# A change to a kernel

A Trainium2 kernel in raw Bass. Each change is traced through the code before it is run; then its result is given, and at the end why.

## The inputs

From the reference program:

~~~python
D_MODEL = 1024
BATCH = 1
SEQ = 256
DEPTH = 2
HEAD_DIM = 64
MOBA_HEADS = 8
SWA_HEADS = 8
SWA_KV_HEADS = 2
MOBA_WIDTH = MOBA_HEADS * HEAD_DIM
SWA_WIDTH = SWA_HEADS * HEAD_DIM
SWA_KV_WIDTH = SWA_KV_HEADS * HEAD_DIM
MIX_WIDTH = MOBA_WIDTH + SWA_WIDTH
IN_WIDTH = 3 * MOBA_WIDTH + SWA_WIDTH + 2 * SWA_KV_WIDTH
MOBA_BLOCK = 256
MOBA_TOPK = 3
MOBA_Q_CHUNK = 32
SWA_WINDOW = 128
D_FF = -(-8 * D_MODEL // (3 * 256)) * 256
ROPE_THETA = 10000.0
EPS = 1e-6
NEG_INF = -1e30
SPLIT_OFFSETS = [MOBA_WIDTH, 2 * MOBA_WIDTH, 3 * MOBA_WIDTH,
                 3 * MOBA_WIDTH + SWA_WIDTH, 3 * MOBA_WIDTH + SWA_WIDTH + SWA_KV_WIDTH]
kernel_name = "hymba_moba_swa_sink_sandwich_trunk"
_drawn_inputs = setup_inputs
def setup_inputs(seed: int = 0) -> dict:
    key = jax.random.key(seed)
    ks = jax.random.split(key, 16)
    f32 = jnp.float32
    def nrm(k, shape, scale):
        return jax.random.normal(k, shape, f32) * scale
    def gain(k, width):
        return 1.0 + 0.05 * jax.random.normal(k, (DEPTH, width), f32)
    return {
        "x": jax.random.normal(ks[0], (BATCH, SEQ, D_MODEL), f32),
        "w_in": nrm(ks[1], (DEPTH, D_MODEL, IN_WIDTH), D_MODEL ** -0.5),
        "b_in": nrm(ks[2], (DEPTH, IN_WIDTH), 0.02),
        "w_out": nrm(ks[3], (DEPTH, MIX_WIDTH, D_MODEL), MIX_WIDTH ** -0.5),
        "g_attn_pre": gain(ks[4], D_MODEL),
        "g_attn_post": gain(ks[5], D_MODEL),
        "g_moba_out": gain(ks[6], MOBA_WIDTH),
        "g_swa_out": gain(ks[7], SWA_WIDTH),
        "attn_sinks": nrm(ks[8], (DEPTH, SWA_HEADS), 0.5),
        "g_ffn_pre": gain(ks[9], D_MODEL),
        "g_ffn_post": gain(ks[10], D_MODEL),
        "w_gate": nrm(ks[11], (DEPTH, D_MODEL, D_FF), D_MODEL ** -0.5),
        "w_up": nrm(ks[12], (DEPTH, D_MODEL, D_FF), D_MODEL ** -0.5),
        "w_down": nrm(ks[13], (DEPTH, D_FF, D_MODEL), D_FF ** -0.5),
    }
def setup_inputs(seed=0):
    import zlib
    import numpy as np
    out = dict(_drawn_inputs(seed))
    spreads = {}
    factors = {'attn_sinks': 3.348}
    for name, (base, spread) in spreads.items():
        noise = np.random.default_rng([zlib.crc32(name.encode()), seed]).standard_normal(out[name].shape)
        drawn = base * np.exp(spread * noise) if base else spread * noise
        out[name] = __import__('jax').numpy.asarray(drawn.astype(out[name].dtype))
    for name, factor in factors.items():
        out[name] = (out[name] * factor).astype(out[name].dtype)
    return out
~~~

## The kernel

This version passes the check below. Parts that the changes do not touch are left out, as marked.

~~~python
from contextlib import ExitStack
import concourse.bass as bass
from concourse import mybir
F32 = mybir.dt.float32
F32R = mybir.dt.float32r
BF16 = mybir.dt.bfloat16
ACT = mybir.ActivationFunctionType
ALU = mybir.AluOpType
AX = mybir.AxisListType
P = 128
D = 1024
T = 2
SEQ = P * T
HEAD = 64
# ... lines 15 to 19 left out
BANK = 512
# ... lines 21 to 23 left out
MOBA, SWA = 0, 1
# ... lines 25 to 37 left out
KF_OWN = 20
# ... lines 39 to 41 left out
EARLY = {0: ((0, 2), (2, 4), (4, 8)), 1: ((0, 2), (2, 4))}
# ... lines 43 to 47 left out
def before(b, slots=SLOTS):
# ... lines 49 to 68 left out
        self.at = {n: i for i, n in enumerate(self.names)}
# ... lines 70 to 76 left out
    def done(self, L, name):
        return L * self.n + self.at[name] + 1
HOLDS = [[] for _ in range(8)]
# ... lines 80 to 98 left out
HOLDS[6] += [("ht", 0, 0, 0), ("qk", 0, 0), ("qk", 1, 0), ("qk", 0, 1), ("qk", 1, 1), ("qk", 2, 0), ("qk", 2, 1),
             ("qk", 3, 0), ("qk", 3, 1), ("mix", SWA, 0), ("mix", SWA, 1), ("mix", MOBA, 0), ("mix", MOBA, 1),
             ("ht", 1, 0, 0)]
HOLDS[7] += [("ht", 0, 1, 0), ("pv", SWA, 0), ("pv", SWA, 1), ("pv", MOBA, 0), ("pv", MOBA, 1), ("ht", 1, 1, 0)]
BANK_OF = {name: b for b in range(8) for name in HOLDS[b]}
def trunk(nc, x_in, b_in, g_attn_pre, g_attn_post, g_moba, g_swa, sinks_in,
          g_ffn_pre, g_ffn_post, w_blocks, cos_in, sin_in, xT_first_in, xT_second_in, out):
    depth = b_in.shape[0]
    with ExitStack() as ctx:
        def sb(name, shape, dt=F32):
            return ctx.enter_context(nc.sbuf_tensor(name, shape, dt))
        def sem(name):
            return ctx.enter_context(nc.semaphore(name))
        x = sb("x", [P, T, D])
        actT = {s: sb("actT_" + s, [P, D // P, SEQ], F32R) for s in "hl"}
        fT = {s: sb("fT_" + s, [P, KF_OWN, SEQ], F32R) for s in "hl"}
        raw = sb("raw", [P, RAW, BLOCK])
        w = {s: sb("w_" + s, [P, SLOTS, BLOCK], F32R) for s in "hl"}
# ... lines 117 to 120 left out
        work = sb("work", [P, 11, BANK])
        stage = work[:, 0, :]
        roped = {(ci, t): work[:, 1 + (T * ci + t - T) % 3, :] for ci in range(1, 4) for t in range(T)}
        probs = work[:, 4:6, :]
        probsT = work[:, 6:8, :]
        o = [work[:, 8 + t, :] for t in range(T)]
        roped.update({(0, t): o[t][:, 0:KV] for t in range(T)})
        rope_tmp = work[:, 10, :]
        y = [work[:, 0:2, :], work[:, 4:6, :]]
        work_row = work[:].rearrange("p a n -> p (a n)")
        xT_row = [work_row[:, 4 * BANK - D // P:4 * BANK + D], work_row[:, 4 * BANK + D:4 * BANK + 2 * D]]
        xT = [work_row[:, 4 * BANK + t * D:4 * BANK + (t + 1) * D].rearrange("p (k n) -> p k n", n=P) for t in range(T)]
        gT = work_row[:, 4 * BANK - D // P:4 * BANK]
        still = work[:, 9, :].bitcast(BF16)
        silu = [work[:, 6 + t, :] for t in range(T)]
        f = [work[:, 8 + t, :] for t in range(T)]
        squares = [work[:, 2 + t, :] for t in range(T)]
        crossed = [work[:, 4 + t, :] for t in range(T)]
# ... lines 139 to 143 left out
        cos = sb("cos", [P, T, HEAD // 2])
        sin = sb("sin", [P, T, HEAD // 2])
# ... lines 146 to 156 left out
        junk = [[silu[t].bitcast(BF16) for t in range(T)], [rope_tmp.bitcast(BF16)] * T]
        bank = [ctx.enter_context(nc.psum_tensor(f"bank{b}", [P, BANK], F32)) for b in range(8)]
        x_in_done = [sem(f"x_in_done{t}") for t in range(T)]
        xT_in_done = [sem(f"xT_in_done{t}") for t in range(T)]
        still_ready = sem("still_ready")
        part_in = {(b, p): sem(f"part_in{b}_{p}") for b in EARLY for p in range(len(EARLY[b]) - 1)}
# ... lines 163 to 179 left out
        full = [sem(f"full{b}") for b in range(8)]
# ... lines 181 to 184 left out
        squares_x = sem("squares_x")
# ... lines 186 to 203 left out
        dve_step = sem("dve_step")
        HELD = [Order(names) for names in HOLDS]
        RAW_IN = [Order([b for b in range(NB) if slot(b, RAW) == n]) for n in range(RAW)]
        USED = Order([b for b in range(NB) if not completes(b, T - 1)])
        tiles = [(ph, t) for ph in range(2) for t in range(T)]
        X_READY, ROWS, SQ_X, R_X, R_Y = (Order(tiles) for _ in range(5))
        SQ_Y = Order([(ph, t, c) for ph, t in tiles for c in range(2)])
# ... lines 211 to 219 stand in the diff
        SINK_ARG, SINK_EXP = Order([0, 1]), Order([0, 1])
        HIT = Order([("ht", 0, 0, 0), ("ht", 0, 0, 1), ("ht", 0, 1, 0), ("ht", 0, 1, 1), ("mix", SWA, 0),
                     ("mix", SWA, 1), ("mix", MOBA, 0), ("mix", MOBA, 1), ("ht", 1, 0, 0), ("ht", 1, 0, 1),
                     ("ht", 1, 1, 0), ("ht", 1, 1, 1)])
        F_PARTS = Order([(c, t) for c in range(FFN_CHUNKS) for t in range(T)])
        def transposed(name):
            if name[0] == "ht":
                return actT, 4 * name[3], 4, name[2]
            if name[0] == "mix":
# ... lines 229 to 241 left out
        def early_cols(b, p):
            n = BLOCKS[b][4]
            return slice(EARLY[b][p][0] * n, EARLY[b][p][1] * n)
        def tokens(t):
            return slice(t * P, (t + 1) * P)
# ... lines 247 to 250 left out
        def _(sp):
            def place_free(sem, count):
                sp.wait_ge(sem, count)
                sp.sem_inc(places_free, 1)
            def load_block(L, b, wait=True):
                r = slot(b, RAW)
                if wait:
                    place_free(lo_ready, L * NB + before(b, RAW) + 1)
                sp.dma_start(raw[:, r, :], w_blocks[L, b]).then_inc(raw_in[r], 16)
            def load_bias(L, ci):
                col, n = PROJ_COLS[ci]
                sp.dma_start(bias[:, ci % 2, 0:n], broadcast(b_in[L, col:col + n], n)).then_inc(bias_in[ci % 2], 16)
            def load_sinks(L):
                sp.dma_start(sinks[:].rearrange("p j i -> p (j i)"), broadcast(sinks_in[L], HEADS)
                             ).then_inc(sinks_loaded, 16)
            def projected(L, ci, t):
                name = ("proj", ci, t)
                place_free(drained[BANK_OF[name]], HELD[BANK_OF[name]].done(L, name) + 1)
            def load_part(b, p):
# ... lines 270 to 285 stand in the diff
                for b in range(RAW + 1, NB):
                    load_block(L, b)
                    if b == 6:
                        place_free(rows_ready, ROWS.done(L, (0, 1)))
                        sp.dma_start(gain_a[:, 0:GROUP], broadcast(g_moba[L], GROUP)).then_inc(gain_a_in, 16)
                        sp.dma_start(gain_a[:, GROUP:D], broadcast(g_swa[L], GROUP)).then_inc(gain_a_in, 16)
                        sp.dma_start(gain_b[:], broadcast(g_attn_post[L], D)).then_inc(gain_b_in, 16)
# ... lines 293 to 301 left out
                    if b == 15:
                        projected(L, 4, 1)
                        sp.dma_start(gain_ffn, broadcast(g_ffn_pre[L], D)).then_inc(gain_ffn_in, 16)
                    if b == 24:
                        place_free(x_ready, X_READY.done(L, (0, 1)))
                        sp.dma_start(gain_b[:], broadcast(g_ffn_post[L], D)).then_inc(gain_b_in, 16)
                if L < depth - 1:
                    following = L + 1
                    place_free(rows_ready, ROWS.done(L, (1, 1)))
                    sp.dma_start(gain_a[:], broadcast(g_attn_pre[following], D)).then_inc(gain_a_in, 16)
# ... lines 312 to 314 left out
                    for b in range(RAW + 1):
                        load_block(following, b)
            sp.wait_ge(x_ready, X_READY.done(depth - 1, (1, 0)))
            sp.dma_start(out[0, tokens(0), :], x[:, 0, :]).then_inc(out_done, 16)
            for c in range(2):
                sp.wait_ge(half_ready, c + 1)
                cols = slice(c * BANK, (c + 1) * BANK)
                sp.dma_start(out[0, tokens(1), cols], x[:, 1, cols]).then_inc(out_done, 16)
            sp.wait_ge(out_done, 16 * 3)
        @block.gpsimd
        def _(pool):
# ... lines 326 to 328 left out
            for t in range(T):
                for half in range(2):
                    b = BANK_OF["ht", 0, t, half]
                    HELD[b].tick(("ht", 0, t, half))
                    pool.sem_inc(full[b], 1)
# ... lines 334 to 352 left out
            def link(L, ins):
                n_step[0] += 1
                ins.then_inc(pool_step, 1)
                pool.wait_ge(pool_step, n_step[0])
            def rms_x(L, ph, t):
                pool.wait_ge(squares_x, SQ_X.done(L, (ph, t)))
                nc.gpsimd.tensor_tensor(ss_x[:, t:t + 1], ss_x[:, t:t + 1], eps, ALU.add).then_inc(eps_added, 1)
                pool.wait_ge(eps_added, R_X.done(L, (ph, t)))
                nc.gpsimd.tensor_tensor(rstd_x[:, t:t + 1], ss_x[:, t:t + 1], minus_half, ALU.pow
                                        ).then_inc(rstd_x_ready, 1)
                R_X.tick((ph, t))
            def rms_y(L, ph, t):
                pool.wait_ge(squares_y, SQ_Y.done(L, (ph, t, 0)))
                link(L, nc.gpsimd.tensor_tensor(ss_y[:, t, 0:1], ss_y[:, t, 0:1], eps, ALU.add))
                pool.wait_ge(squares_y, SQ_Y.done(L, (ph, t, 1)))
# ... lines 368 to 370 left out
                R_Y.tick((ph, t))
            def rms_o(L, g, t):
                b = BANK_OF["pv", g, t]
                pool.wait_ge(drained[b], HELD[b].done(L, ("pv", g, t)) + 1)
# ... lines 375 to 378 left out
            def exchange(L, c, t):
# ... lines 380 to 383 left out
                for i in range(4):
                    for j in range(4):
                        ins = nc.gpsimd.tensor_copy(crossed[t][32 * j:32 * j + 32, i * n:(i + 1) * n],
                                                    squares[t][32 * i:32 * i + 32, j * n:(j + 1) * n])
                ins.then_inc(crossed_in[t], 1)
# ... lines 389 to 411 left out
        def _(act):
            def hi(L, b, wait=True):
                r = slot(b, RAW)
                act.wait_ge(raw_in[r], RAW_IN[r].done(L, b) * 16)
                last = before(b)
                if last < 0 and completes(last % NB, T - 1):
                    pass
                elif completes(last % NB, T - 1):
                    name = completes(last, T - 1)[-1]
                    act.wait_ge(full[BANK_OF[name]], HELD[BANK_OF[name]].done(L, name))
                elif wait:
                    act.wait_ge(block_used, USED.done(L, last % NB) + (USED.n if last >= 0 else 0))
                nc.scalar.activation(w["h"][:, slot(b), :], raw[:, r, :], ACT.Copy).then_inc(hi_ready, 1)
            def hi_early(b, p):
                cols = early_cols(b, p)
                act.wait_ge(part_in.get((b, p), raw_in[b]), 16)
                nc.scalar.activation(w["h"][:, b, cols], raw[:, b, cols], ACT.Copy
                                     ).then_inc(hi_part.get((b, p), hi_ready), 1)
            def hiT_early(t, half):
                if half == 0:
                    act.wait_ge(xT_in_done[t], 16)
                for k in range(4 * half, 4 * half + 4):
                    nc.scalar.activation(actT["h"][:, k, tokens(t)], xT[t][:, k, :], ACT.Copy, scale=gT[:, k:k + 1]
                                         ).then_inc(hiT_first[t], 1)
            def after(L, b):
                for c in freed_by(b):
                    hi(L, c)
            def hiT(L, name):
                b = BANK_OF[name]
                dst, k, nk, t = transposed(name)
                act.wait_ge(full[b], HELD[b].done(L, name))
                nc.scalar.activation(dst["h"][:, k:k + nk, tokens(t)],
                                     bank[b][:, 0:nk * P].rearrange("p (k n) -> p k n", k=nk), ACT.Copy
                                     ).then_inc(hiT_ready, 1)
                HIT.tick(name)
            def hi_f(L, c, t):
                act.wait_ge(crossed_in[t], f_count(L, c))
# ... lines 449 to 455 stand in the diff
            def sum_y(L, ph, t, halves=(0, 1)):
                for c in halves:
                    name = ("down" if ph else "out", t, c)
                    b = BANK_OF[name]
                    act.wait_ge(full[b], HELD[b].done(L, name))
                    nc.scalar.activation(y[t][:, c, :], bank[b][:], ACT.Square, scale=D ** -0.5,
                                         accum_out=ss_y[:, t, c:c + 1]).then_inc(squares_y, 1)
                    SQ_Y.tick((ph, t, c))
            def keep_qk(L, ci, t):
                b = BANK_OF["qk", ci, t]
                act.wait_ge(full[b], HELD[b].done(L, ("qk", ci, t)))
                dst = (kT[SWA], qT[SWA], kT[MOBA], qT[MOBA])[ci]
                n = dst.shape[1]
                nc.scalar.activation(dst[:, :, tokens(t)], bank[b][:, 0:n * P].rearrange("p (i n) -> p i n", i=n),
                                     ACT.Copy).then_inc(drained[b], 1)
            def exps(L, g, r):
# ... lines 472 to 474 left out
                for j in range(2):
                    if (g, r) != (SWA, 0):
                        pg, pr = rounds[rounds.index((g, r)) - 1]
                        act.wait_ge(full[4 + j], HELD[4 + j].done(L, ("pt", pg, pr, j)))
                    for n, i in enumerate(pairs):
                        last = nc.scalar.activation(probs[:, j, n * keys:(n + 1) * keys],
                                                    bank[4 + j][:, n * keys:(n + 1) * keys], ACT.Exp,
# ... lines 482 to 484 left out
            def keep_probsT(L, g, r):
                for j in range(2):
                    act.wait_ge(full[4 + j], HELD[4 + j].done(L, ("pt", g, r, j)))
                    if (g, r) != (SWA, 0):
                        pg, pr = rounds[rounds.index((g, r)) - 1]
                        if j == 0 or pr == 1:
                            act.wait_ge(probsT_used, PV.done(L, (pg, pr, j)))
                        else:
                            act.wait_ge(full[7], HELD[7].done(L, ("pv", pg, ROUNDS[pr][0])))
                    nc.scalar.activation(probsT[:, j, :], bank[4 + j][:], ACT.Copy).then_inc(drained[4 + j], 1)
# ... lines 495 to 498 left out
            def sum_o(L, g, t):
                b = BANK_OF["pv", g, t]
                act.wait_ge(o_ready, O_READY.done(L, (g, t)))
                nc.scalar.activation(bank[b][:], o[t], ACT.Square, scale=GROUP ** -0.5, accum_out=ss_o[:, t:t + 1]
                                     ).then_inc(drained[b], 1)
            def silus(L, c, t):
                n = min(BANK, FF - c * BANK)
                b = BANK_OF["gate", c, t]
                act.wait_ge(full[b], HELD[b].done(L, ("gate", c, t)))
                if c == 0:
                    act.wait_ge(rstd_x_ready, R_X.done(L, (1, t)))
                else:
                    bu = BANK_OF["up", c - 1, t]
# ... lines 512 to 534 stand in the diff
                    keep_qk(L, 0, 0)
                    keep_qk(L, 1, 0)
                    after(L, 1)
                    after(L, 2)
                else:
                    hiT(L, ("ht", 0, 1, 0))
                    hiT(L, ("ht", 0, 1, 1))
                    keep_qk(L, 0, 0)
                    keep_qk(L, 1, 0)
                    after(L, 0)
                    after(L, 1)
                    after(L, 2)
                exps(L, SWA, 0)
                sink_exps(L, 0)
                keep_qk(L, 0, 1)
# ... lines 550 to 557 stand in the diff
                exps(L, SWA, 2)
                sink_exps(L, 1)
# ... lines 560 to 567 stand in the diff
                hiT(L, ("mix", SWA, 0))
                keep_probsT(L, MOBA, 0)
                after(L, 7)
                exps(L, MOBA, 1)
                hiT(L, ("mix", SWA, 1))
# ... lines 573 to 575 left out
                hiT(L, ("mix", MOBA, 0))
# ... lines 577 to 581 left out
                hiT(L, ("mix", MOBA, 1))
# ... lines 583 to 620 left out
                if L < depth - 1:
                    hi(L + 1, 0)
# ... lines 623 to 626 left out
                    hi(L + 1, 1)
                    hi(L + 1, 2)
                sum_y(L, 1, 1)
                if L < depth - 1:
                    hi(L + 1, 3)
# ... lines 632 to 634 left out
        def _(dve):
            PER_LAYER = 20
            n_step = [0]
            def link(L, ins):
                n_step[0] += 1
                ins.then_inc(dve_step, 1)
# ... lines 641 to 645 left out
            def after(L, b):
                for c in freed_by(b):
                    lo(L, c)
            def lo_early(b, p):
                cols = early_cols(b, p)
                if (b, p) in hi_part:
                    dve.wait_ge(hi_part[b, p], 1)
                else:
                    dve.wait_ge(hi_ready, b + 1)
                nc.vector.tensor_tensor(w["l"][:, b, cols], raw[:, b, cols], w["h"][:, b, cols].bitcast(F32),
                                        ALU.subtract).then_inc(lo_part.get((b, p), lo_ready), 1)
# ... lines 657 to 662 left out
            def loT(L, name):
                b = BANK_OF[name]
                dst, k, nk, t = transposed(name)
                dve.wait_ge(hiT_ready, HIT.done(L, name))
                nc.vector.tensor_tensor(dst["l"][:, k:k + nk, tokens(t)],
                                        bank[b][:, 0:nk * P].rearrange("p (k n) -> p k n", k=nk),
                                        dst["h"][:, k:k + nk, tokens(t)].bitcast(F32), ALU.subtract
                                        ).then_inc(drained[b], 1)
            def scale_rows(L, ph, t):
                if ph == 0:
# ... lines 673 to 675 left out
                gain = gain_ffn if ph else gain_a[:]
# ... lines 677 to 679 left out
            def project(L, ci, t):
                b = BANK_OF["proj", ci, t]
                n = PROJ_COLS[ci][1]
                if t == 0:
                    dve.wait_ge(bias_in[ci % 2], (L * (3 - ci % 2) + ci // 2 + 1) * 16)
                if ci == 0:
                    dve.wait_ge(rstd_x_ready, R_X.done(L, (0, t)))
                dve.wait_ge(full[b], HELD[b].done(L, ("proj", ci, t)))
                dst = v[MOBA][:, t, :] if ci == 4 else stage
                if ci < 4 and (L, ci, t) != (0, 0, 0):
                    dve.wait_ge(rotated, turned(L, (ci, t)) - 1)
                if ci == 0:
                    n = KV
                    nc.vector.scalar_tensor_tensor(v[SWA][:, t, :], bank[b][:, KV:2 * KV], rstd_x[:, t:t + 1],
                                                   bias[:, 0, KV:2 * KV], ALU.mult, ALU.add)
                nc.vector.scalar_tensor_tensor(dst[:, 0:n], bank[b][:, 0:n], rstd_x[:, t:t + 1],
                                               bias[:, ci % 2, 0:n], ALU.mult, ALU.add).then_inc(drained[b], 1)
                if ci < 4:
                    rotate(L, ci, t, n)
            def rotate(L, ci, t, n):
# ... lines 700 to 704 left out
                if (ci, t) in ((2, 1), (3, 0), (3, 1)):
                    past = {(2, 1): (1, 0), (3, 0): (1, 1), (3, 1): (2, 0)}[ci, t]
                    held = BANK_OF[("qk", *past)]
                    dve.wait_ge(full[held], HELD[held].done(L, ("qk", *past)))
                dve.wait_ge(drained[b], HELD[b].done(L, ("proj", ci, t)) + 1)
# ... lines 710 to 716 left out
                straight, crossed = (m[:, 0:n].rearrange("p (j i d) -> p j i d", j=2, d=HEAD) for m in (stage, rope_tmp))
                dst = roped[ci, t][:, 0:n].rearrange("p (i j d) -> p j i d", j=2, d=HEAD)
                nc.vector.tensor_tensor(dst[:, :, :, 0:half], straight[:, :, :, 0:half], crossed[:, :, :, half:HEAD],
                                        ALU.subtract)
                nc.vector.tensor_tensor(dst[:, :, :, half:HEAD], straight[:, :, :, half:HEAD], crossed[:, :, :, 0:half],
                                        ALU.add).then_inc(rotated, 1)
            def maxima(L, g, r):
                t, pairs = ROUNDS[r]
                n = len(pairs)
                i = slice(pairs[0], pairs[0] + n)
# ... lines 727 to 734 left out
                for j in range(2):
                    dve.wait_ge(full[4 + j], HELD[4 + j].done(L, ("scores", g, r, j)))
                    for q, head in enumerate(pairs):
                        own = bank[4 + j][:, q * keys:(q + 1) * keys]
                        ins = nc.vector.tensor_tensor_reduce(
                            own, own, mask, SCALE, sinks[:, j, head:head + 1] if g == SWA else NEG,
                            ALU.add, ALU.max, top[:, j, head:head + 1])
                link(L, ins)
# ... lines 743 to 750 left out
            def normalise(L, g, t):
                b = BANK_OF["pv", g, t]
                sums = row_sum[:, g, t, :, :].rearrange("p j i -> p (j i)")
                dve.wait_ge(full[b], HELD[b].done(L, ("pv", g, t)))
# ... lines 755 to 758 left out
                nc.vector.tensor_tensor(o[t].rearrange("p (h d) -> p h d", h=HEADS),
                                        bank[b][:].rearrange("p (h d) -> p h d", h=HEADS),
                                        sums.unsqueeze(2).broadcast_to([P, HEADS, HEAD]), ALU.mult
# ... lines 762 to 770 left out
            def scale_y(L, ph, t):
                for c in range(2):
                    name = ("down" if ph else "out", t, c)
                    b = BANK_OF[name]
                    if (t, c) == (0, 0):
                        dve.wait_ge(gain_b_in, (L * 2 + ph + 1) * 16)
                    dve.wait_ge(squares_y, SQ_Y.done(L, (ph, t, c)))
                    nc.vector.tensor_tensor(y[t][:, c, :], bank[b][:], gain_b[:, c * BANK:(c + 1) * BANK], ALU.mult
                                            ).then_inc(drained[b], 1)
            def update_x(L, ph, t):
                b = BANK_OF["down" if ph else "out", t, 1]
                dve.wait_ge(drained[b], HELD[b].done(L, ("down" if ph else "out", t, 1)) + 1)
                dve.wait_ge(rstd_y_ready, R_Y.done(L, (ph, t)))
                nc.vector.scalar_tensor_tensor(x[:, t, :], y[t].rearrange("p a n -> p (a n)"), rstd_y[:, t:t + 1],
                                               x[:, t, :], ALU.mult, ALU.add).then_inc(x_ready, 1)
                X_READY.tick((ph, t))
            def finish_x():
                name = ("down", 1, 1)
                b = BANK_OF[name]
                dve.wait_ge(drained[b], HELD[b].done(depth - 1, name) + 1)
                dve.wait_ge(rstd_y_ready, R_Y.done(depth - 1, (1, 1)))
                for c in range(2):
                    cols = slice(c * BANK, (c + 1) * BANK)
                    nc.vector.scalar_tensor_tensor(x[:, 1, cols], y[1][:, c, :], rstd_y[:, 1:2], x[:, 1, cols],
                                                   ALU.mult, ALU.add).then_inc(half_ready, 1)
            def swiglu(L, c, t):
                n = min(BANK, FF - c * BANK)
                b = BANK_OF["up", c, t]
                dve.wait_ge(full[b], HELD[b].done(L, ("up", c, t)))
                bg = BANK_OF["gate", c, t]
                dve.wait_ge(drained[bg], HELD[bg].done(L, ("gate", c, t)) + 1)
                if c:
                    dve.wait_ge(squares_ready[t], f_count(L, c - 1))
                nc.vector.scalar_tensor_tensor(f[t][:, 0:n], bank[b][:, 0:n], rstd_x[:, t:t + 1], silu[t][:, 0:n],
                                               ALU.mult, ALU.mult).then_inc(drained[b], 1)
            def squares_f(L, c, t):
                b = BANK_OF["up", c, t]
                n = P * f_blocks(c)
                dve.wait_ge(drained[b], HELD[b].done(L, ("up", c, t)) + 1)
# ... lines 810 to 816 left out
                nc.vector.tensor_tensor(f_part("l", c, t), f_view(c, t), f_part("h", c, t).bitcast(F32), ALU.subtract
                                        ).then_inc(f_lo_ready, 1)
            nc.vector.memset(still, 0.0).then_inc(still_ready, 1)
            dve.wait_ge(xT_in_done[0], 16)
            loT_early(0, 0)
# ... lines 822 to 830 stand in the diff
            lo(0, 2)
# ... lines 832 to 840 stand in the diff
                    after(L, 1)
                    after(L, 2)
                    normalise(L, SWA, 0)
                    maxima(L, SWA, 1)
                    project(L, 2, 0)
                else:
                    project(L, 0, 0)
# ... lines 848 to 850 left out
                    project(L, 1, 0)
                    project(L, 0, 1)
# ... lines 853 to 855 left out
                    project(L, 1, 1)
                    project(L, 2, 0)
# ... lines 858 to 860 left out
                project(L, 2, 1)
                if L:
                    after(L, 3)
                project(L, 3, 0)
# ... lines 865 to 869 left out
                project(L, 3, 1)
# ... lines 871 to 873 left out
                project(L, 4, 0)
                scale_o(L, SWA, 1)
                loT(L, ("mix", SWA, 0))
# ... lines 877 to 880 left out
                project(L, 4, 1)
                loT(L, ("mix", SWA, 1))
                scale_o(L, MOBA, 0)
                after(L, 8)
                loT(L, ("mix", MOBA, 0))
# ... lines 886 to 890 left out
                loT(L, ("mix", MOBA, 1))
# ... lines 892 to 956 left out
        def _(pe):
            def claim(L, name):
                b = BANK_OF[name]
                HELD[b].tick(name)
                pe.wait_ge(drained[b], HELD[b].before(L, name) + 1)
                return bank[b]
            def landed(L, name):
                b = BANK_OF[name]
                pe.wait_ge(drained[b], HELD[b].done(L, name) + 1)
            def multiply(L, t, b, halves=(0, 1)):
                m, k0, nk, col, n = BLOCKS[b]
                first = k0 == (4 if m == "out" else 0)
                final = completes(b, t)
                if m == "in":
                    names = [("proj", (b + 1) // 2, t)]
                elif m == "down":
                    names = [("down", t, c) for c in range(2)]
                elif m == "out":
                    names = [("out", t, col // BANK)]
                else:
                    names = [(m, col // BANK, t)]
                if halves[0] == 0:
                    if t == 0:
                        pe.wait_ge(lo_ready, L * NB + b + 1)
                    if first:
                        for name in names:
                            claim(L, name)
                left, at = (fT, k0) if m == "down" else (actT, k0)
                if m == "down" and k0 >= KF_OWN:
                    left, at = actT, k0 - KF_OWN
                n = min(n, BANK)
                right = {s: w[s][:, slot(b), :].rearrange("p (k n) -> p k n", k=nk) for s in "hl"}
                steps = [(k, s, r, name) for k in range(halves[0] * nk // 2, (halves[-1] + 1) * nk // 2)
                         for s, r in (("h", "h"), ("h", "l"), ("l", "h")) for name in names]
                if final:
                    steps.sort(key=lambda step: names.index(step[3]))
                for k, s, r, name in steps:
                    c = name[2] if m == "down" else 0
                    ins = nc.tensor.matmul(bank[BANK_OF[name]][:, 0:n], left[s][:, at + k, tokens(t)],
                                           right[r][:, k, c * BANK:c * BANK + n],
                                           start=first and k == 0 and (s, r) == ("h", "h"),
                                           stop=name in final and k == nk - 1 and (s, r) == ("l", "h"))
                    if name in final and k == nk - 1 and (s, r) == ("l", "h"):
                        ins.then_inc(full[BANK_OF[name]], 1)
                if t == T - 1 and halves[-1] == 1 and not final:
                    ins.then_inc(block_used, 1)
                    USED.tick(b)
            def early(b, t, p, *products, last=False):
                name = ("proj", b, t)
                nk, n = BLOCKS[b][2], BLOCKS[b][4]
                right = {s: w[s][:, b, :].rearrange("p (k n) -> p k n", k=nk) for s in "hl"}
                for s, r in products:
                    if (b, p) in hi_part:
                        pe.wait_ge((lo_part if r == "l" else hi_part)[b, p], 1)
                    else:
                        pe.wait_ge(lo_ready if r == "l" else hi_ready, b + 1)
                    for k in range(*EARLY[b][p]):
                        first = k == 0 and (s, r) == ("h", "h")
                        if first:
                            claim(0, name)
                        pe.wait_ge((loT_first if s == "l" else hiT_first)[t], k + 1)
                        ins = nc.tensor.matmul(bank[BANK_OF[name]][:, 0:n], actT[s][:, k, tokens(t)], right[r][:, k, :],
                                               start=first,
                                               stop=last and (s, r) == products[-1] and k == nk - 1)
                return ins
            def warm(n):
                pe.wait_ge(still_ready, 1)
                for _ in range(n):
                    nc.tensor.matmul(bank[5][:], still[:, 0:P], still[:, P:P + BANK], start=True, stop=True)
            def transpose(L, name, src, n):
                out_ = claim(L, name)
                for q in range(n):
                    ins = nc.tensor.transpose(out_[:, q * P:(q + 1) * P], src(q), ident[:])
                ins.then_inc(full[BANK_OF[name]], 1)
            def rows(L, ph, t):
                pe.wait_ge(rows_ready, ROWS.done(L, (ph, t)))
                for half in range(2):
                    transpose(L, ("ht", ph, t, half), lambda q: y[t][:, half, q * P:(q + 1) * P], 4)
            def qk(L, ci, t):
                pe.wait_ge(rotated, turned(L, (ci, t)))
                transpose(L, ("qk", ci, t), lambda q: roped[ci, t][:, q * P:(q + 1) * P], 1 if ci == 0 else 4)
            def scores(L, g, r):
                t, pairs = ROUNDS[r]
                keys = P * (t + 1)
                last_q, last_k = (("qk", 1, t), ("qk", 0, t)) if g == SWA else (("qk", 3, t), ("qk", 2, t))
                for name in (last_q, last_k):
                    landed(L, name)
                for j in range(2):
                    claim(L, ("scores", g, r, j))
                for n, i in enumerate(pairs):
                    for j in range(2):
                        side = slice(j * HEAD, (j + 1) * HEAD)
                        last = n == len(pairs) - 1
                        ins = nc.tensor.matmul(bank[4 + j][:, n * keys:(n + 1) * keys], qT[g][side, i, tokens(t)],
                                               kT[g][side, i if g == MOBA else 0, 0:keys], start=n == 0, stop=last)
                        if last:
                            ins.then_inc(full[4 + j], 1)
            def probs_transposed(L, g, r, j):
                pe.wait_ge(drained[4 + j], HELD[4 + j].done(L, ("scores", g, r, j)) + 1)
                transpose(L, ("pt", g, r, j), lambda q: probs[:, j, q * P:(q + 1) * P], 4)
            def values(L, g, r, j):
                t, pairs = ROUNDS[r]
                if r < 2 and j == 0:
                    claim(L, ("pv", g, t))
                landed(L, ("pt", g, r, j))
                b = BANK_OF["pv", g, t]
                blocks = t + 1
                if j == 0:
                    ci = 0 if g == SWA else 4
                    landed(L, ("proj", ci, t))
                for n, i in enumerate(pairs):
                    h = 4 * j + i
# ... lines 1069 to 1076 stand in the diff
                    ins.then_inc(probsT_used, 1)
                    PV.tick((g, r, j))
            def mix(L, g, t):
                pe.wait_ge(o_scaled, O_SCALED.done(L, (g, t)))
                transpose(L, ("mix", g, t), lambda q: o[t][:, q * P:(q + 1) * P], 4)
            def f_landed(L, c):
                pe.wait_ge(f_lo_ready, F_PARTS.done(L, (c, T - 1)))
            def rows_landed(L, ph, t):
                for half in range(2):
                    landed(L, ("ht", ph, t, half))
            hh, hl, lh = ("h", "h"), ("h", "l"), ("l", "h")
# ... lines 1088 to 1097 stand in the diff
            early(1, 1, 0, hh, lh)
            early(1, 0, 0, hl)
            early(1, 1, 0, hl)
            early(1, 0, 1, hh, lh)
            early(1, 1, 1, hh, lh)
            early(1, 0, 1, hl)
            early(1, 1, 1, hl).then_inc(block_used, 1)
            USED.tick(1)
            pe.wait_ge(const_ready, 8)
            for L in range(depth):
                if L == 0:
                    multiply(L, 0, 2)
# ... lines 1110 to 1135 stand in the diff
                    multiply(L, 0, 1)
                    multiply(L, 0, 2)
                    rows(L, 0, 1)
                    qk(L, 0, 0)
                    multiply(L, 0, 3)
                    rows_landed(L, 0, 1)
                    multiply(L, 1, 0)
                    qk(L, 1, 0)
                    multiply(L, 1, 1)
                    multiply(L, 1, 2)
# ... lines 1146 to 1167 stand in the diff
                multiply(L, 1, 5)
                qk(L, 2, 1)
                multiply(L, 1, 6, (0,))
                probs_transposed(L, SWA, 2, 0)
                probs_transposed(L, SWA, 2, 1)
                multiply(L, 1, 6, (1,))
                values(L, SWA, 2, 0)
                values(L, SWA, 2, 1)
                multiply(L, 0, 7)
                qk(L, 3, 0)
                multiply(L, 0, 8, (0,))
                scores(L, MOBA, 0)
                qk(L, 3, 1)
                multiply(L, 0, 8, (1,))
                multiply(L, 1, 7, (0,))
                mix(L, SWA, 0)
# ... lines 1184 to 1192 stand in the diff
                multiply(L, 0, 9, (0,))
# ... lines 1194 to 1206 stand in the diff
                probs_transposed(L, MOBA, 2, 1)
                multiply(L, 0, 12, (0,))
# ... lines 1209 to 1216 stand in the diff
                landed(L, ("mix", MOBA, 1))
                multiply(L, 1, 11, (0,))
                rows(L, 1, 0)
                multiply(L, 1, 11, (1,))
                multiply(L, 1, 12)
# ... lines 1222 to 1226 left out
                rows(L, 1, 1)
# ... lines 1228 to 1245 left out
                for b in range(NB - 4, NB):
                    if b == NB - 2:
                        if L < depth - 1:
                            rows(L + 1, 0, 0)
                    multiply(L, 1, b)
def kernel(**inputs):
# ... lines 1252 to 1264 left out
    steps = np.arange(0, HEAD, 2, dtype=np.float32) / np.float32(HEAD)
# ... lines 1266 to 1279 left out
~~~

## The check

Each version is built for the chip and then run in the instruction-level simulator with its race detector on. The run must end, and the outputs must be finite and agree with the reference within bounds. A version can fail by a data race, a semaphore race, a deadlock, NaN or inf, wrong values, a read of memory that it has not written, or a refusal by the build. The simulator fills memory that was never written with NaN and refuses most reads of bytes that still belong to an earlier tile.

## Change 1, to the kernel above

~~~diff
--- before.py
+++ after.py
@@ -211,9 +211,9 @@
         groups = [(SWA, 0), (SWA, 1), (MOBA, 0), (MOBA, 1)]
         O_READY, R_O, O_SCALED = (Order(groups) for _ in range(3))
         later = [(1, 1), (2, 0), (2, 1), (3, 0), (3, 1)]
-        turns = [[(0, 0), (0, 1), (1, 0)] + later, [(0, 0), (1, 0), (0, 1)] + later]
+        turns = [(0, 0), (1, 0), (0, 1)] + later
         def turned(L, key):
-            return len(turns[0]) * L + turns[min(L, 1)].index(key) + 1
+            return len(turns) * L + turns.index(key) + 1
         rounds = [(g, r) for g in (SWA, MOBA) for r in range(3)]
         MAX = Order(rounds)
         PV = Order([(g, r, j) for g, r in rounds for j in range(2) if r == 1 or j == 0])
@@ -270,16 +270,19 @@
                 cols = early_cols(b, p)
                 sp.dma_start(raw[:, b, cols], w_blocks[0, b, :, cols]).then_inc(part_in.get((b, p), raw_in[b]), 16)
             sp.dma_start(xT_row[0], xT_first_in).then_inc(xT_in_done[0], 16)
-            for b in EARLY:
-                for p in range(len(EARLY[b])):
-                    load_part(b, p)
+            load_part(0, 0)
+            load_part(0, 1)
+            sp.dma_start(xT_row[1], xT_second_in).then_inc(xT_in_done[1], 16)
+            load_part(0, 2)
+            load_part(1, 0)
+            load_part(1, 1)
             load_block(0, 2, wait=False)
             load_bias(0, 0)
             sp.dma_start(cos[:], cos_in.rearrange("(t p) n -> p t n", p=P)).then_inc(tables_in, 16)
             sp.dma_start(sin[:], sin_in.rearrange("(t p) n -> p t n", p=P)).then_inc(tables_in, 16)
             sp.dma_start(x[:, 0, :], x_in[0, 0:P, :]).then_inc(x_in_done[0], 16)
+            load_block(0, 3)
             sp.dma_start(x[:, 1, :], x_in[0, P:SEQ, :]).then_inc(x_in_done[1], 16)
-            load_block(0, 3)
             load_sinks(0)
             load_bias(0, 1)
             for L in range(depth):
@@ -449,7 +452,7 @@
                 nc.scalar.activation(f_part("h", c, t), f_view(c, t), ACT.Copy).then_inc(f_hi_ready, 1)
                 F_PARTS.tick((c, t))
             def sum_x(L, ph, t):
-                into = junk[ph][t] if (L, ph) != (0, 0) else work[:, t, :].bitcast(BF16)
+                into = junk[ph][t] if (L, ph) != (0, 0) else work[:, 9 * t, :].bitcast(BF16)
                 nc.scalar.activation(into, x[:, t, :], ACT.Square, scale=D ** -0.5,
                                      accum_out=ss_x[:, t:t + 1]).then_inc(squares_x, 1)
                 SQ_X.tick((ph, t))
@@ -512,23 +515,22 @@
                     act.wait_ge(drained[bu], HELD[bu].done(L, ("up", c - 1, t)) + 1)
                 nc.scalar.activation(silu[t][:, 0:n], bank[b][:, 0:n], ACT.Silu, scale=rstd_x[:, t:t + 1]
                                      ).then_inc(drained[b], 1)
-            act.wait_ge(xT_in_done[0], 16)
-            nc.scalar.dma_start(xT_row[1], xT_second_in).then_inc(xT_in_done[1], 16)
             hiT_early(0, 0)
             hi_early(0, 0)
             hi_early(0, 1)
             hiT_early(0, 1)
+            hiT_early(1, 0)
             hi_early(0, 2)
-            hiT_early(1, 0)
             hiT_early(1, 1)
             hi_early(1, 0)
             hi_early(1, 1)
             hi(0, 2, wait=False)
             act.wait_ge(x_in_done[0], 16)
             sum_x(0, 0, 0)
+            hi(0, 3)
             act.wait_ge(x_in_done[1], 16)
+            act.wait_ge(full[BANK_OF["proj", 0, 0]], HELD[BANK_OF["proj", 0, 0]].done(0, ("proj", 0, 0)))
             sum_x(0, 0, 1)
-            hi(0, 3)
             for L in range(depth):
                 if L == 0:
                     after(L, 0)
@@ -550,8 +552,11 @@
                 keep_probsT(L, SWA, 0)
                 after(L, 3)
                 keep_qk(L, 1, 1)
-                after(L, 4)
+                if L:
+                    after(L, 4)
                 exps(L, SWA, 1)
+                if L == 0:
+                    after(L, 4)
                 sum_o(L, SWA, 0)
                 keep_probsT(L, SWA, 1)
                 keep_qk(L, 2, 0)
@@ -560,8 +565,8 @@
                 keep_qk(L, 2, 1)
                 keep_probsT(L, SWA, 2)
                 after(L, 5)
+                keep_qk(L, 3, 0)
                 after(L, 6)
-                keep_qk(L, 3, 0)
                 sum_o(L, SWA, 1)
                 keep_qk(L, 3, 1)
                 exps(L, MOBA, 0)
@@ -822,9 +827,9 @@
             lo_early(0, 0)
             lo_early(0, 1)
             loT_early(0, 1)
-            lo_early(0, 2)
             dve.wait_ge(xT_in_done[1], 16)
             loT_early(1, 0)
+            lo_early(0, 2)
             loT_early(1, 1)
             lo_early(1, 0)
             lo_early(1, 1)
@@ -832,9 +837,9 @@
             for L in range(depth):
                 if L == 0:
                     project(L, 0, 0)
-                    project(L, 0, 1)
                     lo(L, 3)
                     project(L, 1, 0)
+                    project(L, 0, 1)
                     after(L, 0)
                     maxima(L, SWA, 0)
                     project(L, 1, 1)
@@ -1069,8 +1074,11 @@
                     cols = slice(h * HEAD, (h + 1) * HEAD) if g == MOBA else slice(j * HEAD, (j + 1) * HEAD)
                     for kb in range(blocks):
                         at = (n * blocks + kb) * P
-                        ins = nc.tensor.matmul(bank[b][:, h * HEAD:(h + 1) * HEAD], probsT[:, j, at:at + P],
-                                               v[g][:, kb, cols], start=kb == 0, stop=kb == blocks - 1)
+                        for side in range(2):
+                            rows = slice(side * HEAD, (side + 1) * HEAD)
+                            ins = nc.tensor.matmul(bank[b][rows, h * HEAD:(h + 1) * HEAD],
+                                                   probsT[:, j, at + side * HEAD:at + (side + 1) * HEAD],
+                                                   v[g][:, kb, cols], start=kb == 0, stop=kb == blocks - 1)
                 if j == 1 and r != 1:
                     ins.then_inc(full[b], 1)
                 else:
@@ -1088,10 +1096,10 @@
             warm(16)
             early(0, 0, 0, hh, lh, hl)
             early(0, 0, 1, hh, lh, hl)
+            early(0, 1, 0, hh, lh, hl)
+            early(0, 1, 1, hh, lh, hl)
             early(0, 0, 2, hh, lh)
             early(0, 0, 2, hl, last=True).then_inc(full[BANK_OF["proj", 0, 0]], 1)
-            early(0, 1, 0, hh, hl, lh)
-            early(0, 1, 1, hh, hl, lh)
             early(0, 1, 2, hh, hl)
             early(0, 1, 2, lh, last=True).then_inc(full[BANK_OF["proj", 0, 1]], 1)
             early(1, 0, 0, hh, lh)
@@ -1110,26 +1118,11 @@
                     multiply(L, 1, 2)
                     multiply(L, 0, 3)
                     qk(L, 0, 0)
+                    multiply(L, 1, 3, (0,))
                     qk(L, 1, 0)
-                    multiply(L, 1, 3, (0,))
+                    multiply(L, 1, 3, (1,))
                     scores(L, SWA, 0)
                     qk(L, 0, 1)
-                    multiply(L, 1, 3, (1,))
-                    multiply(L, 0, 4)
-                    probs_transposed(L, SWA, 0, 0)
-                    probs_transposed(L, SWA, 0, 1)
-                    multiply(L, 1, 4, (0,))
-                    values(L, SWA, 0, 0)
-                    values(L, SWA, 0, 1)
-                    qk(L, 1, 1)
-                    multiply(L, 1, 4, (1,))
-                    scores(L, SWA, 1)
-                    multiply(L, 0, 5)
-                    multiply(L, 0, 6, (0,))
-                    probs_transposed(L, SWA, 1, 0)
-                    probs_transposed(L, SWA, 1, 1)
-                    multiply(L, 0, 6, (1,))
-                    qk(L, 2, 0)
                 else:
                     rows_landed(L, 0, 0)
                     multiply(L, 0, 0)
@@ -1146,22 +1139,21 @@
                     scores(L, SWA, 0)
                     multiply(L, 1, 3)
                     qk(L, 0, 1)
-                    multiply(L, 0, 4, (0,))
-                    probs_transposed(L, SWA, 0, 0)
-                    multiply(L, 0, 4, (1,))
-                    probs_transposed(L, SWA, 0, 1)
-                    multiply(L, 1, 4, (0,))
-                    values(L, SWA, 0, 0)
-                    values(L, SWA, 0, 1)
-                    qk(L, 1, 1)
-                    multiply(L, 1, 4, (1,))
-                    scores(L, SWA, 1)
-                    multiply(L, 0, 5)
-                    multiply(L, 0, 6, (0,))
-                    probs_transposed(L, SWA, 1, 0)
-                    probs_transposed(L, SWA, 1, 1)
-                    qk(L, 2, 0)
-                    multiply(L, 0, 6, (1,))
+                multiply(L, 0, 4)
+                probs_transposed(L, SWA, 0, 0)
+                multiply(L, 1, 4, (0,))
+                probs_transposed(L, SWA, 0, 1)
+                qk(L, 1, 1)
+                values(L, SWA, 0, 0)
+                values(L, SWA, 0, 1)
+                multiply(L, 1, 4, (1,))
+                scores(L, SWA, 1)
+                multiply(L, 0, 5)
+                multiply(L, 0, 6, (0,))
+                probs_transposed(L, SWA, 1, 0)
+                multiply(L, 0, 6, (1,))
+                probs_transposed(L, SWA, 1, 1)
+                qk(L, 2, 0)
                 values(L, SWA, 1, 0)
                 values(L, SWA, 1, 1)
                 scores(L, SWA, 2)
@@ -1184,9 +1176,8 @@
                 multiply(L, 1, 7, (1,))
                 probs_transposed(L, MOBA, 0, 0)
                 probs_transposed(L, MOBA, 0, 1)
-                multiply(L, 1, 8, (0,))
+                multiply(L, 1, 8)
                 values(L, MOBA, 0, 0)
-                multiply(L, 1, 8, (1,))
                 values(L, MOBA, 0, 1)
                 scores(L, MOBA, 1)
                 landed(L, ("mix", SWA, 0))
@@ -1194,13 +1185,15 @@
                 mix(L, SWA, 1)
                 multiply(L, 0, 9, (1,))
                 probs_transposed(L, MOBA, 1, 0)
+                multiply(L, 0, 10, (0,))
                 probs_transposed(L, MOBA, 1, 1)
-                multiply(L, 0, 10, (0,))
+                multiply(L, 0, 10, (1,))
                 values(L, MOBA, 1, 0)
                 values(L, MOBA, 1, 1)
                 mix(L, MOBA, 0)
                 scores(L, MOBA, 2)
-                multiply(L, 0, 10, (1,))
+                landed(L, ("mix", SWA, 1))
+                multiply(L, 1, 9, (0,))
                 landed(L, ("mix", MOBA, 0))
                 multiply(L, 0, 11)
                 probs_transposed(L, MOBA, 2, 0)
@@ -1209,8 +1202,7 @@
                 values(L, MOBA, 2, 0)
                 values(L, MOBA, 2, 1)
                 multiply(L, 0, 12, (1,))
-                landed(L, ("mix", SWA, 1))
-                multiply(L, 1, 9)
+                multiply(L, 1, 9, (1,))
                 multiply(L, 1, 10, (0,))
                 mix(L, MOBA, 1)
                 multiply(L, 1, 10, (1,))
~~~

### Trace

1. Hunks in order.
 - `turns`: one list, (0,0),(1,0),(0,1)+later, for both layers.
 - SP start: `xT_row[1]` loads on SP after part (0,1). `load_block(0, 3)` moves ahead of the `x[:, 1]` load.
 - `sum_x`: the layer-0 junk for t=1 moves from work slot 1 to slot 9.
 - ACT start: the `xT_row[1]` DMA and its wait go, `hiT_early(1,0)` precedes `hi_early(0,2)`, `hi(0,3)` precedes the x1 wait, and a wait on full of proj(0,0) is added.
 - ACT loop: in layer 0 `after(4)` follows `exps(SWA,1)`. `keep_qk(3,0)` precedes `after(6)`.
 - DVE start: `loT_early(1,0)` precedes `lo_early(0,2)`. In layer 0 `project(0,1)` follows `project(1,0)`.
 - `values`: each product is split into two 64-partition outputs.
 - PE: the early order changes, the two layer branches share one sequence, qk(1,1) precedes values(SWA,0), and block 9 at t=1 is halved.

2. `turned`. Layer 0 DVE runs project(0,0), (1,0), (0,1), (1,1), so rotated reaches 1, 2, 3, 4. `turned` gives (1,0)=2, (0,1)=3, (1,1)=4. Layer 1 prints project(0,0), (1,0), (0,1), (1,1), (2,0): 9 to 13 with len 8. The stage wait is `turned - 1`, so project(0,1) waits for 2. PE issues qk 00, 10, 01, 11, 20, which matches HOLDS[6].

3. The `xT_row[1]` load. Row 0 covers columns 2040..3071 and row 1 covers 3072..4095, so they are disjoint and each has its own semaphore. Is gT, which arrives with row 0, present for t=1? ACT waits `xT_in_done[0]` in `hiT_early(0,0)` and DVE waits on it at its start; both precede the t=1 work.

4. SP now waits in `load_block(0,3)` before issuing x1. With three raw slots (blocks 0..RAW are preloaded and block 3 is the first to wait) this needs lo_ready 1, from `lo_early(0,2)`. DVE gets there through xT_in_done[1] and loT_early(1,0). ACT issues hiT00, hi00, hi01, hiT01, hiT10, hi02 with no x wait. Everything SP must supply (row 1, part 2) is issued before the block, so there is no cycle. Raw slot 0 is free then, since every lo part waited for its hi part.

5. Junk in slot 9. That is `still`, read by `warm(16)`, and also `o[1]`, hence roped(0,1). Does ACT overwrite it while the PE reads? The added `act.wait_ge(full[BANK_OF["proj", 0, 0]], ...)` is met by the last matmul of early(0,0,2), issued after warm. The Trainium skill's TensorE page says matmuls complete in program order, so the reads are over. The DVE memset is ordered through still_ready. The next writer, the rotate of (0,1), follows `rstd_x_ready` for t=1, which follows squares_x from this same activation. Slot 1 now has no junk, so roped(1,0) may be written before sum_x(0,0,1) without conflict.

6. Does that full wait deadlock? early(0,0,2) needs hi and lo of block 0 and actT of t=0. It also follows early(0,1,0/1), which needs hiT_first[1] and loT_first[1] up to 4; ACT and DVE issue half 0 of t=1 earlier. claim(("proj",0,1)) while proj(0,0) is open needs separate banks; those HOLDS lines are left out, so the printed lines do not settle it. The start flag is still on (h,h), k=0, which comes first in hh, lh, hl.

7. DVE layer 0: project(0,0), then lo(3) needing hi_ready 4. ACT issues hi(0,3) ahead of the x1 wait, fine. project(1,0) needs multiply(0,2), which needs lo_ready 3, already given, and bias slot 1, which SP issues after x1. Then project(0,1). PE multiply(0,3) and multiply(1,3,(0,)) may claim banks of proj(0,·); project(0,1) needs no later PE work, so either claim can be met.

8. qk(1,1) before values(SWA,0). It needs rotated 4 and bank 6 drained by keep_qk(0,1). DVE layer 0: maxima(SWA,0), project(1,1), then normalise. ACT: keep_qk(0,1), keep_probsT(SWA,0), after(3), keep_qk(1,1). No edge points to values. For layer 1, lines 853 to 855 precede project(1,1) and are left out; a normalise there would cycle, but nothing shown puts it there.

9. Rest of the merged sequence. pt(SWA,1,1) after multiply(0,6,(1,)) adds no claim; qk(2,0) still follows both pt, as ACT's keep_probsT then keep_qk(2,0) requires. In layer 0 `after(4)` after exps(SWA,1) still keeps blocks in order, and PE multiply(1,4,(1,)) precedes scores(SWA,1).

10. `keep_qk(3,0)` before `after(6)`. Could DVE's after(6) then wait for ACT, ACT for qk(3,0), and qk(3,0) for a later DVE instruction? project(3,0) is printed directly after after(3), hence before any after(6). The old order already needed maxima(SWA,2) before block 6 was finished, because multiply(1,6,(1,)) follows pt(SWA,2). PE adds only values(SWA,2), multiply(0,7) and qk(3,0) itself. The claim for proj(4,0) rests on hidden banks, with earlier projections the natural holders.

11. `values` split. Per kb, side 0 writes partitions 0..63 and side 1 writes 64..127 of `bank[b]`, M=64, K=128, lhsT columns at+0..63 and at+64..127. Query rows match the output rows. Does the second start at kb=0 clear side 0's bits before kb=1? The PSUM page of the Trainium skill gives the clear as bank times written quadrants: 0,1 against 2,3. For t=1 the order is start/start/add/add, with each half kept. Starting a new head clears bits only of finished heads. Start partition 64 is a legal column tile. The increment sits on side 1's last matmul and in-order completion covers side 0. `rows` is local to `values`, so the outer function `rows` still resolves elsewhere.

12. Block 9. mix(MOBA,0) already claims bank 6 after mix(SWA,1) has drained, so the moved `landed` adds no edge. multiply(1,9,(0,)) claims out(1,0) earlier, now ahead of pt(MOBA,2); its bank is not printed, and a shared bank 4 or 5 would break the order, yet those two carry scores. project(4,1) precedes loT(mix SWA 1), so projection banks are free. The half (1,) has start False and no claim, and ticks USED 9 before 10. multiply(1,8) in one piece and pt(MOBA,1,1) after half of block 10 touch no new bank.

13. Weighing. No printed line shows a fault. The riskiest new access is ACT's write of slot 9 over `still`, closed by the full wait for proj(0,0) and, on the other side, by rstd_x_ready. Residual risk is in unprinted bank holders and DVE lines, where a deadlock would be the form. The forecast is a pass.

Verdict before the run: it passes the check (chance of passing: 83 in 100).

### Result

The version passed the check. It also gave the right result on a Trainium2 chip.

## Why change 1 passed

A near version failed with a data race:

~~~text
RaceCondition: Single-core race (core 0)
WRITE(work) without proper synchronization with prior op WRITE(work) which is Activation instruction #25, but this WRITE is only synchronized with Activation instructions through #24.
Prior Instruction I-1017 : ACT Activation wait:S[x_in_done1]>=16 out=[dt.bfloat16@work_set+1024:[[11264, 128], [1, 1024]], dt.float32@norms_set+1:[[16, 128], [1, 1]]] in=[dt.float32@x_set+1024:[[2048, 128], [1, 1024]], 0, 0.03125, 0] func=ActivationFunctionType.Square  update:S[squares_x]++1
[cut]
~~~

From that version to this one:

~~~diff
--- before.py
+++ after.py
@@ -453,5 +453,5 @@
                 F_PARTS.tick((c, t))
             def sum_x(L, ph, t):
-                into = junk[ph][t] if (L, ph) != (0, 0) else work[:, t, :].bitcast(BF16)
+                into = junk[ph][t] if (L, ph) != (0, 0) else work[:, 9 * t, :].bitcast(BF16)
                 nc.scalar.activation(into, x[:, t, :], ACT.Square, scale=D ** -0.5,
                                      accum_out=ss_x[:, t:t + 1]).then_inc(squares_x, 1)
@@ -530,4 +530,5 @@
             hi(0, 3)
             act.wait_ge(x_in_done[1], 16)
+            act.wait_ge(full[BANK_OF["proj", 0, 0]], HELD[BANK_OF["proj", 0, 0]].done(0, ("proj", 0, 0)))
             sum_x(0, 0, 1)
             for L in range(depth):
~~~

In layer 0 the vector engine now runs `project(L, 1, 0)` before `project(L, 0, 1)`. Only `if ci == 0:` waits for `rstd_x_ready`, so the rotate that writes `roped[1, 0]`, work slot 1, is no longer behind the t=1 statistics. In the old order `project(L, 0, 1)` came first, and its wait covered `sum_x(0, 0, 1)`.

The near version still sent that Square's throwaway output to `work[:, t, :]`. Its message shows the t=1 Square writing `work_set+1024` in bf16, which is slot 1, as Activation #25. A later write to work was ordered only through #24. The message does not print the second instruction; it is likely the rotate of (1, 0), since `lo(L, 3)` waits on the `hi(0, 3)` issued just before that Square.

This version uses `work[:, 9 * t, :]`, slot 9. Those bytes are `still`, read by `warm(16)`, so the added wait on `full[BANK_OF["proj", 0, 0]]` holds the Square until `early(0, 0, 2, hl, last=True)` ends. The Trainium skill's TensorE page says matmuls complete in program order, so the warm-up reads are over. The next writer of slot 9, the rotate of (0, 1), still waits for `R_X.done(L, (0, t))` at t=1. Slot and order come from the code, the missing order from the message.

The trace in hindsight. Step 5 decided it: it named slot 9 as `still` and `roped(0,1)`, closed both sides, and noted that "Slot 1 now has no junk", which is the near version's fault. One reason is overstated: step 9 says that ACT's `keep_probsT` then `keep_qk(2,0)` requires qk(2,0) to follow both pt, but the bank 6 claim of qk(2,0) waits only for the earlier `keep_qk(1,1)`, so the printed lines show no such need. The order it describes is right, and the verdict does not rest on it. The result settles for the checker what rested on left-out lines: the proj(0,0) and proj(0,1) banks in step 6, the layer 1 DVE lines in step 8, the holder of proj(4,0) in step 10, and the bank of out(1,0) in step 12. Step 4's three raw slots were inferred, not printed. Step 10 listed `multiply(0,7)` as added before qk(3,0) without testing its `lo_ready` wait, which the pass also settles. The good chip result agrees with step 11's split of `values` by quadrants.

To carry over. When work is reordered on one engine, find which write relied on a neighbour's wait that now comes later, throwaway outputs included. When such an output moves to another slot, check that slot's last reader and next writer.
